# A change to a kernel

A Trainium2 kernel in raw Bass. Each change is traced through the code before it is run; then its result is given, and at the end why.

## The inputs

From the reference program:

~~~python
D_MODEL = 1024
BATCH = 1
SEQ = 256
DEPTH = 2
D_MIX = D_MODEL
HEAD_DIM = 64
RET_HEADS = 4
RET_WIDTH = RET_HEADS * HEAD_DIM
RET_CHUNK = 128
ROPE_BASE = 10000.0
NSA_HEADS = 8
NSA_KV_HEADS = 2
NSA_GROUP = NSA_HEADS // NSA_KV_HEADS
NSA_WIDTH = NSA_HEADS * HEAD_DIM
NSA_KV_WIDTH = NSA_KV_HEADS * HEAD_DIM
CMP_LEN = 32
CMP_STRIDE = 16
SEL_LEN = 64
N_SELECT = 16
WINDOW = 512
NSA_QBLOCK = 64
N_BRANCH = 3
FORCE_SCORE = 1.0e4
LRU_WIDTH = D_MIX - RET_WIDTH - NSA_WIDTH
LRU_BLOCKS = 4
LRU_BLOCK_DIM = LRU_WIDTH // LRU_BLOCKS
CONV_WIDTH = 4
LRU_C = 8.0
DEEPNORM_ALPHA = (2.0 * DEPTH) ** 0.25
DEEPNORM_BETA = (8.0 * DEPTH) ** -0.25
LN_EPS = 1e-5
IN_SIZES = (RET_WIDTH,) * 4 + (NSA_WIDTH,) + (NSA_KV_WIDTH,) * 6 + (NSA_WIDTH, NSA_HEADS * N_BRANCH, LRU_WIDTH, LRU_WIDTH)
D_IN = sum(IN_SIZES)
IN_SPLIT_POINTS = tuple(int(v) for v in np.cumsum(IN_SIZES)[:-1])
DEPTH_2 = 1
GRID_W = 64
CTX_LEN = 256
EPS = 1e-6
MLSTM_HEADS = 4
MLSTM_DH = 128
MLSTM_CHUNK = 128
def setup_inputs(seed=0):
    out = dict(first_inputs(seed))
    for name, value in second_inputs(seed + 1).items():
        if name != "x":
            out[name + "_2"] = value
    return out
def setup_inputs(seed=0):
    import zlib
    import numpy as np
    out = dict(_drawn_inputs(seed))
    spreads = {}
    factors = {'lru_b_a': 8.0,
     'lru_b_x': 8.0,
     'norm_mix_g_2': 3.138,
     'mlstm_norm_g_2': 16.994,
     'attn_q_norm_g_2': 8.0,
     'attn_k_norm_g_2': 8.0,
     'attn_sink_2': 8.0,
     'norm_ffn_g_2': 4.5}
    for name, (base, spread) in spreads.items():
        noise = np.random.default_rng([zlib.crc32(name.encode()), seed]).standard_normal(out[name].shape)
        drawn = base * np.exp(spread * noise) if base else spread * noise
        out[name] = __import__('jax').numpy.asarray(drawn.astype(out[name].dtype))
    for name, factor in factors.items():
        out[name] = (out[name] * factor).astype(out[name].dtype)
    return out
~~~

## The kernel

This version passes the check below. Parts that the changes do not touch are left out, as marked.

~~~python
import concourse.bass as bass
from concourse import mybir
from contextlib import ExitStack
import numpy as np
F32 = mybir.dt.float32
I32 = mybir.dt.int32
U32 = mybir.dt.uint32
ALU = mybir.AluOpType
ACT = mybir.ActivationFunctionType
AX = mybir.AxisListType
P = 128
D = 1024
KC = D // P
S = 256
TT = S // P
# ... lines 16 to 33 left out
NBANK = 6
NACC = 2
EH = 8
TOPK = 16
# ... lines 38 to 40 left out
NDIAG = 8
# ... lines 42 to 69 left out
def constants():
# ... lines 71 to 77 left out
    for h in range(4):
        lg = np.log(1.0 - 2.0 ** (-5.0 - h))
        diff = i[None, :] - i[:, None]
        diag = np.where(diff >= 0, np.exp(np.maximum(diff, 0) * lg), 0.0) * HD ** -0.5
        off = np.exp((diff + P) * lg) * HD ** -0.5
        c[:, C_DECAY + h * P:C_DECAY + (h + 1) * P] = diag
        c[:, C_DECAY + (4 + h) * P:C_DECAY + (5 + h) * P] = off
    half = HD // 2
# ... lines 86 to 92 left out
    for ang, cc, cs in ((ang_a, C_COSA, C_SINA), (ang_b, C_COSB, C_SINB)):
        cos, sin = np.cos(ang), np.sin(ang)
        for t in range(TT):
            r = slice(t * P, (t + 1) * P)
            c[:, cc + t * HD:cc + (t + 1) * HD] = np.concatenate([cos[r], cos[r]], 1)
            c[:, cs + t * HD:cs + (t + 1) * HD] = np.concatenate([-sin[r], sin[r]], 1)
    full = np.full((P, P), NEG)
# ... lines 100 to 103 left out
        at = C_MM + (d * TT + t) * 512
# ... lines 105 to 121 left out
def program(nc, a, out):
# ... lines 123 to 126 left out
    def sem(name):
        if name not in sems:
            sems[name] = ctx.enter_context(nc.semaphore(name))
        return sems[name]
    def sb(name, width, dt=F32):
        return ctx.enter_context(nc.sbuf_tensor(name, [P, width], dt))
    with ctx:
# ... lines 134 to 146 left out
        def take(n, at=None):
            if at is None:
                at = used["a"]
                used["a"] += n
                assert used["a"] <= ARENA, used
            return arena[:, at:at + n]
# ... lines 153 to 178 left out
        psum = [ctx.enter_context(nc.psum_tensor(f"bank{b}", [P, 512], F32)) for b in range(NBANK + NACC)]
# ... lines 180 to 182 left out
        x3 = x[:, :].rearrange("p (t d) -> p t d", t=TT)
# ... lines 184 to 231 left out
        gate_mix = take(D)
        gate_ffn = take(D)
        gate_rows = (gate_mix, gate_ffn)
        assert used["a"] <= early_end
        rt_a = take(512)
        rt_b = take(512)
        aq = take(TT * 512).rearrange("p (t c) -> p t c", t=TT)
        probs2 = take(3 * 512).rearrange("p (j c) -> p j c", j=3)
        probs2T = take(2 * 512).rearrange("p (j c) -> p j c", j=2)
        hl = take(TT * D).rearrange("p (t d) -> p t d", t=TT)
        mqT = take(MH * S).rearrange("p (h s) -> p h s", h=MH)
        mo_t = take(TT * 512).rearrange("p (t c) -> p t c", t=TT)
        aqT = take(4 * S).rearrange("p (r s) -> p r s", r=4)
        akT = take(512)
        soft = hl
        softT = arena[:, 9 * D + TT * 512:9 * D + TT * 512 + 2 * D].rearrange("p (j c) -> p j c", j=2)
        aT = take(4 * S).rearrange("p (k s) -> p k s", k=4)
        norm_g = take(512)
        gates = take(8 * 512).rearrange("p (j c) -> p j c", j=8)
        cond.append(gates[:, 6:8, :].rearrange("p j c -> p (j c)").rearrange("p (k c) -> p k c", k=4))
        rows_at = used["a"]
        take(8 * 512)
        rows = [arena[0:8, rows_at + j * 512:rows_at + (j + 1) * 512] for j in range(8)]
        m_lat = aqT.rearrange("p r s -> p (r s)").rearrange("p (t c) -> p t c", t=TT)
        dw = [hT[:, 2 * j:2 * j + 2, 0:S] for j in range(4)], [hl[:, j // 2, (j % 2) * 512:(j % 2 + 1) * 512].rearrange(
            "p (a c) -> p a c", a=2) for j in range(4)]
        mT = mkT[:, 0:2, :].rearrange("p a (b s) -> p (a b) s", b=2)
        g_rows = [g_diag[:, j * 512:(j + 1) * 512] for j in range(2)]
        spread_rows = [arena[:, rows_at + j * 512:rows_at + (j + 1) * 512] for j in (0, 1, 2, 3, 4, 7)] + g_rows
        mrgT = arena[:, ARENA - 2 * D:ARENA].rearrange("p (k s) -> p k s", k=KC)
        gates_t = gates.rearrange("p j c -> p (j c)").rearrange("p (n s) -> p n s", n=16)
        assert used["a"] <= ARENA
        used["a"] = 9 * D
        h2 = take(TT * D).rearrange("p (t d) -> p t d", t=TT)
        pqT = take(16 * S).rearrange("p (l s) -> p l s", l=16)
        score = take(TT * 16 * NKEY).rearrange("p (t l n) -> p t l n", t=TT, l=16)
        cand = take(TOPK * TOPK)
# ... lines 269 to 274 stand in the diff
        best = take(2 * TOPK)
        bexp = take(2 * TOPK)
        bpos = take(TOPK).bitcast(U32)
        bhl = take(2 * TOPK).bitcast(U32)
        fhl = take(2 * TOPK)
        sel1 = take(TOPK)
        sel2 = take(TOPK)
        esum = take(8)
        idx = take(2 * TOPK).bitcast(I32)
        gate_of = take(2 * TOPK)
        dots = take(2 * TOPK)
        g_sq = take(2 * GROUP)
        g_in = take(2 * GROUP)
        g_tanh = take(2 * GROUP)
        g_dot = take(2 * GROUP)
        wcur = take(4 * GROUP)
        diag = take(NDIAG * P).rearrange("p (j c) -> p j c", j=NDIAG)
        pair = ([arena[:, r * 2 * D:(r + 1) * 2 * D] for r in range(3)] + [take(2 * D) for _ in range(3)]
                + [const[:, C_TRIL:C_TRIL + 2 * D]]
                + [wring[:, r * 2 * D:(r + 1) * 2 * D] for r in range(6)]
                + [hT_all[:, r * 2 * D:(r + 1) * 2 * D] for r in range(2)]
                + [pqT.rearrange("p l s -> p (l s)")[:, 0:2 * D]]
                + [const[:, C_TRIL + 2 * D:C_TRIL + 4 * D]]
                + [score[:, 1].rearrange("p l n -> p (l n)")]
# ... lines 299 to 305 stand in the diff
        APART = ROWS - 4
        LEAD = 3
        def values_nth(at):
            return sum(1 for n in range(APART, at + 1) if slot_of[n] == slot_of[at])
        def slots_in(chunk):
            p = place[chunk][0]
            if chunk == ("pq", 0, 2):
                return [7 + 2 * p, QUERY_SLOT]
            return {IN_CONST: [6, 16], IN_ARENA: [1, 2]}.get(p, [7 + 2 * p, 8 + 2 * p])
        LAST_EARLY, QUERY_SLOT, GATES_SLOT, ONCE = 17, 4, 3, 18
        BRANCH_SLOT = 8 + 2 * place[("br", 0, 1)][0]
        freed_by = {n: ("wo2", 1, 1) for n in [5] + slots_in(("wo2", 0, 1))}
        freed_by.update({n: ("wo2", 0, 1) for n in slots_in(("wo2", 0, 0))})
        freed_by.update({n: ("pq", c, 3, 1) for c in (1, 2, 3) for n in slots_in(("pq", 0, c))})
        freed_by.update({n: ("ps", 1, 3) for n in (13, 14, 15)})
        freed_by.update({n: ("bm", 1, 1) for n in (0, BRANCH_SLOT)})
        new_slots = {0: [LAST_EARLY, ONCE, 0, BRANCH_SLOT, GATES_SLOT] + slots_in(("wo2", 0, 0)) + [5] + slots_in(("wo2", 0, 1)),
                     78: slots_in(("pq", 0, 1)), 95: slots_in(("pq", 0, 2)), 112: slots_in(("pq", 0, 3)), 122: [13, 14, 15]}
        slot_of, use_no, last_user, fresh = [], [], {}, []
        for n in range(ROWS):
            fresh += new_slots.get(n, [])
            if n == 70:
                last_score = last_user.pop(LAST_EARLY)
            if fresh:
                r = fresh.pop(0)
            else:
                r = min(last_user, key=last_user.get)
            slot_of.append(r)
            use_no.append(sum(1 for q in slot_of[:-1] if q == r))
            if r != ONCE:
                last_user[r] = n
        sub = hT[:, :, 0:S].rearrange("p k (j n) -> p k j n", j=2)
        pieces = {}
        plan = [(1, ("head1",))] + [(row, ("q", 1, n + 1, 0)) for n, row in enumerate((3, 5, 7))] + [(9, ("ps", 0, 1)), (11, ("pT", 1))]
        plan += [(row, ("q", 2, n, 0)) for n, row in enumerate((13, 17, 21, 25))] + [(29, ("ps", 0, 2))]
        plan += [(row, ("q", 0, n, 1)) for n, row in enumerate((15, 19, 23, 27))]
# ... lines 342 to 349 left out
        def filler(group):
            return pieces.get(starts[group] + sizes[group] - 1, [])
        assert sum(len(filler(g)) for g in range(len(sizes))) == len(plan)
# ... lines 353 to 355 left out
        for h in range(2, TT * EH):
# ... lines 357 to 360 left out
        u_row, v_row = [p[:, 0:D] for p in pair], [p[:, D:2 * D] for p in pair]
# ... lines 362 to 400 left out
        jobs = {}
# ... lines 402 to 406 left out
        def full(eng, name):
            j = jobs[name]
            eng.wait_ge(bank_full[j.bank], j.nth + 1)
            return psum[j.bank]
        def free(ins, name):
            ins.then_inc(bank_free[jobs[name].bank], 1)
        def taken(eng, name):
            j = jobs[name]
            eng.wait_ge(bank_free[j.bank], j.nth + 1)
# ... lines 416 to 446 left out
        def _(pe):
            def job(name, kind="rot"):
# ... lines 449 to 451 left out
                jobs[name] = Done(bank, nth)
                if nth:
                    pe.wait_ge(bank_free[bank], nth)
                return psum[bank]
            def finish(ins, name):
                ins.then_inc(bank_full[jobs[name].bank], 1)
# ... lines 458 to 500 left out
            def idle_products():
                pe.wait_ge(sem("zeros"), 1)
                zeros = cmp_pad.rearrange("p t h n -> p (t h n)")
                for cols in (256, 256, 256, 128):
                    pe.matmul(psum[NBANK + 1][:, 0:cols], zeros[:, 0:P], zeros[:, 0:cols], start=True, stop=True)
            idle_products()
            for layer in range(DEPTH):
                L = layer
                xin = xT if L else x_in
                def x_columns(t):
                    pe.wait_ge(sem("x_next"), TT * (L - 1) + t + 1)
                    for half in range(2):
                        transposes(("xT", L, t, half),
                                   [x3[:, t, (4 * half + j) * P:(4 * half + j + 1) * P] for j in range(4)])
# ... lines 515 to 570 left out
                for n, name in enumerate(("lr", "li")):
                    bank = job((name, L))
                    for b in range(2):
                        for s in range(2):
                            r = slice(s * HD, (s + 1) * HD)
# ... lines 576 to 602 left out
                for t in range(TT):
                    two = [job(("nc", L, t, g)) for g in range(2)]
                    for h in range(4):
                        for g in range(2):
                            r = slice(g * HD, (g + 1) * HD)
# ... lines 608 to 613 left out
                for j, (s, t) in enumerate(((0, 0), (0, 1), (1, 1))):
                    two = [job(("rs", L, j, odd)) for odd in range(2)]
                    for n in range(2):
                        for odd in range(2):
                            r = slice(odd * HD, (odd + 1) * HD)
# ... lines 619 to 638 left out
                def nsa_scores(p):
                    t, r = rounds[p]
                    nk = (t + 1) * P
                    for g in range(2):
                        half = slice(g * HD, (g + 1) * HD)
# ... lines 644 to 653 left out
                def nsa_values(p):
# ... lines 655 to 657 left out
                    bank = psum[jobs[("no", L, t)].bank]
# ... lines 659 to 661 left out
                    for n in range(last + 1):
                        for g in range(2):
                            half = slice(g * HD, (g + 1) * HD)
                            if n == 0:
                                n_of = slice(CMP_P * g, CMP_P * g + CMP_N)
# ... lines 667 to 768 left out
            def attn_scores(p):
                t, r = rounds[p]
                for g in range(2):
                    half = slice(g * HD, (g + 1) * HD)
# ... lines 773 to 802 left out
            def attn_values(p):
# ... lines 804 to 806 left out
                bank = psum[jobs[("ao", t)].bank]
                for g in range(2):
                    taken(pe, ("aT_", 2 * p + g))
                for s in range(4):
                    for g in range(2):
                        half = slice(g * HD, (g + 1) * HD)
# ... lines 813 to 868 left out
            def mlstm_values(i):
# ... lines 870 to 872 left out
                bank = psum[jobs[("mo", t)].bank]
# ... lines 874 to 943 left out
            def queries(c, b, t):
# ... lines 945 to 947 left out
                if c == 2:
                    if (b, t) == (0, 0):
                        for part in range(2):
                            pe.wait_ge(sem(f"in_pq2_{part}"), 16)
                    low, high = [pair[n].rearrange("p (k c) -> p k c", k=4) for n in slots_in(("pq", 0, 2))]
                    bank = job(("pq", c, b, t))
                    for k in range(KC):
                        ins = pe.matmul(bank[:, 0:P], (low if k < 4 else high)[:, k % 4, b * P:(b + 1) * P],
                                        xT[:, k, t * P:(t + 1) * P], start=(k == 0), stop=(k == KC - 1))
                    finish(ins, ("pq", c, b, t))
                    return
                w = weights(("pq", 0, c)).rearrange("p (k c) -> p k c", k=KC)
                finish(project_t(job(("pq", c, b, t)), 0, w, b * P, xT[:, :, t * P:(t + 1) * P], P), ("pq", c, b, t))
                if t and b == 3:
                    w_used(("pq", 0, c), ("pq", c, b, t))
            def key_scores_of(t, c):
                for b in range(4):
                    taken(pe, ("pq", c, b, t))
                key_scores(t, c)
            branch("ba", aT, 1, 1)
            w_used(("br", 0, 0), ("ba", 1, 1))
            latent_transposes(0)
            taken(pe, ("mT", 0))
            branch("bm", mT, 0, 0)
            branch("bm", mT, 1, 0)
            latent_transposes(1)
            out_rows(0, 0)
            out_rows(1, 0)
            taken(pe, ("mT", 1))
            branch("bm", mT, 0, 1)
            modulated_transposes(0)
            first_head()
            branch("bm", mT, 1, 1)
            rows_back(0)
            out_rows(0, 1)
            out_rows(1, 1)
            for t in range(TT):
                sums_of = [job(("pv", t, half), "rot" if t else "acc") for half in range(2)]
                for n in range(EH * TOPK):
                    at = t * EH * TOPK + n
                    pe.wait_ge(sem("diag_ready"), at + 1)
                    if at >= APART:
                        pe.wait_ge(sem(f"values_full{slot_of[at]}"), 16 * values_nth(at))
                    for half in range(2):
                        ins = pe.matmul(sums_of[half][:, :], diag[:, at % NDIAG, :], v_row[slot_of[at]][:, half * 512:(half + 1) * 512],
                                        start=(n == 0), stop=(n == EH * TOPK - 1), skip_group_check=True)
                        if n == EH * TOPK - 1 and half == 0:
                            finish(ins, ("pv", t, 0))
                    ins.then_inc(sem("row_used"), 1)
                    if at + 1 == ROWS or group_of[at + 1] != group_of[at]:
                        for piece in filler(group_of[at]):
                            if piece[0] == "head1":
                                head_queries(1)
                                queries(1, 0, 0)
                                head_scores(1)
                            elif piece[0] == "q":
                                queries(*piece[1:])
                            elif piece[0] == "h2":
                                rows_back(1)
                            elif piece[0] == "pT":
                                modulated_transposes(1)
                            else:
                                key_scores_of(*piece[1:])
        @block.sync
        def _(sp):
            x_at = w_at = 0
            for n, (x_to, w_to) in enumerate(FIRST):
                if x_to > x_at:
                    x_part = slice(x_at * S, x_to * S)
                    sp.dma_start(x[:, x_part], a["xT"][:, x_part]).then_inc(sem(f"in_xT{n}"), 16)
                w_part = slice(w_at * 512, w_to * 512)
                sp.dma_start(slot(("w1", 0, 1))[:, w_part], a["w1"][0, 1][:, w_part]).then_inc(sem(f"w_first{n}"), 16)
                x_at, w_at = x_to, w_to
            for chunk in loads:
                s, nth = place[chunk]
                if chunk == ("wo2", 0, 1):
                    sp.wait_ge(sem("mlstm_mu"), MH)
                elif chunk == ("w2", 0, 2):
                    sp.wait_ge(sem("y_lru"), DEPTH)
                elif chunk == ("pq", 0, 0):
                    full(sp, ("mo", 1))
                elif chunk == ("pq", 0, 2):
                    low, high = slots_in(chunk)
                    taken(sp, ("ba", 1, 1))
                    sp.dma_start(pair[high], a["pq"][2][:, 2 * D:4 * D]).then_inc(sem("in_pq2_1"), 16)
                    full(sp, ("bm", 0, 1))
                    sp.dma_start(pair[low], a["pq"][2][:, 0:2 * D]).then_inc(sem("in_pq2_0"), 16)
                    continue
                elif chunk == ("pq", 0, 3):
# ... lines 1037 to 1047 left out
                if chunk == ("ada", 0, 2):
                    full(sp, ("ng", 0, 3))
                    sp.dma_start(x3, a["x"].rearrange("(t p) d -> p t d", p=P)).then_inc(sem("in_x"), 16)
                kind, L, c = chunk
                dst = slot(chunk)
                if chunk == ("w1", 0, 1):
                    continue
# ... lines 1055 to 1061 left out
                    if L:
                        sp.wait_ge(sem("x_next"), TT * L)
                    for j, name in enumerate(("ln_g", "ln_b")):
                        sp.dma_start(ln_gb[:, j, :], a[name][L:L + 1, :].to_broadcast([P, D])).then_inc(sem("in_ln"), 16)
                    if L == DEPTH - 1:
                        sp.dma_start(hc_x, a["ctx"].rearrange("(t p) d -> p t d", p=P)).then_inc(sem("in_ctx"), 16)
                if chunk == ("w1", 0, 0):
                    sp.dma_start(par[:, :], a["par"]).then_inc(sem("in_const"), 16)
                    sp.dma_start(const[:, :], a["const"]).then_inc(sem("in_const"), 16)
                if chunk == ("w1", 0, 2):
                    sp.dma_start(sink, a["sink"].to_broadcast([P, 8])).then_inc(sem("in_small"), 16)
                    sp.dma_start(qk_g[:, 0, :], a["q_g"].to_broadcast([P, HD])).then_inc(sem("in_small"), 16)
                    sp.dma_start(qk_g[:, 1, :], a["k_g"].to_broadcast([P, HD])).then_inc(sem("in_small"), 16)
                    for j in range(2):
                        sp.dma_start(cond[j], a["cond"][j:j + 1, :].to_broadcast([P, D]).rearrange("p (k c) -> p k c", k=4)
                                     ).then_inc(sem("in_cond"), 16)
                if chunk == ("pq", 0, 0):
                    sp.dma_start(hT[:, :, 0:S], a["sk"].rearrange("p (k c) -> p k c", k=KC)).then_inc(sem("in_sk"), 16)
                if chunk == ("w2", 0, 6):
                    for n, (m, adds) in enumerate(((2, 2), (5, 3))):
                        sp.wait_ge(sem("ada_bias"), adds)
                        sp.dma_start(scratch[n:n + 1, :].rearrange("o (k p) -> p (o k)", p=P), modT[:, m, :, 0],
                                     allow_slow_non_contiguous=True).then_inc(sem("gate_out"), 16)
                    sp.wait_ge(sem("gate_rows"), 1)
                    full(sp, ("fc",))
                    for d in range(2):
                        sp.dma_start(scratch[2 + 2 * d:4 + 2 * d, :].rearrange("a (b c) -> (a b) c", b=2),
                                     rows[5 + d][4 * d:4 * d + 4, :]).then_inc(sem("keys_out"), 16)
                    sp.wait_ge(sem("gate_out"), 32)
                    for n in range(2):
                        sp.dma_start(gate_rows[n], scratch[n:n + 1, :].to_broadcast([P, D])).then_inc(sem("gates_in"), 16)
                    sp.wait_ge(sem("keys_out"), 32)
                    for h in range(MH):
                        for d in range(2):
                            row = scratch[2 + 2 * d + h // 2:3 + 2 * d + h // 2, (h % 2) * 512:(h % 2 + 1) * 512]
                            sp.dma_start(spread_rows[2 * h + d], row.to_broadcast([P, 512])).then_inc(sem(f"key_rows{h}"), 16)
                if chunk == ("w2", 0, 3):
                    sp.wait_ge(sem("x_next"), TT * DEPTH)
                    sp.dma_start(norm_g, a["norm_g"].to_broadcast([P, 512])).then_inc(sem("in_norm_g"), 16)
# ... lines 1101 to 1107 stand in the diff
        def _(act):
            def link(ins, name, counts={}):
                counts[name] = counts.get(name, 0) + 1
                ins.then_inc(sem(name), 1)
                act.wait_ge(sem(name), counts[name])
            def copy(dst, src, scale=1.0):
                return act.activation(dst, src, ACT.Copy, scale=scale)
            def values_and_gates(tt):
                bank = full(act, ("akv", tt))
                copy(akv[:, tt, :], bank[:, 0:256])
                free(copy(gate_tok[:, tt, :], bank[:, 256:GATED]), ("akv", tt))
            def modulated(name, t, half, shift, j, at):
                bank = full(act, (name, t, half))
                for b in range(4):
                    k = 4 * half + b
                    ins = act.activation(hT[:, k, at + t * P:at + (t + 1) * P], bank[:, b * P:(b + 1) * P], ACT.Identity,
                                         scale=modT[:, shift + 1, k, j:j + 1], bias=modT[:, shift, k, j:j + 1])
                    if name == "pT" and t == 0 and b < 3:
                        ins.then_inc(sem(f"pT_columns{half}"), 1)
                free(ins, (name, t, half))
            def context(n):
                if n < 4:
                    bank = full(act, ("mkc", n))
                    free(copy(mkT[:, n, 0:S], bank[:, 0:S], K_SCALE), ("mkc", n))
                elif n < 8:
                    tt, half = divmod(n - 4, 2)
                    bank = full(act, ("mvc", n))
                    free(copy(mv[:, tt, half * S:(half + 1) * S], bank[:, 0:S]), ("mvc", n))
            def branch_gate(n):
                if n == 12:
                    act.wait_ge(sem("ada_used"), 12)
                bank = full(act, ("gate", n))
                free(act.activation(gates[:, n // 2, (n % 2) * S:(n % 2 + 1) * S], bank[:, 0:S], ACT.Tanh, scale=0.5), ("gate", n))
            for L in range(DEPTH):
                for t, half in ((0, 0), (0, 1), (1, 0)) if L else ():
                    bank = full(act, ("xT", L, t, half))
                    free(copy(xT[:, 4 * half:4 * half + 4, t * P:(t + 1) * P], bank[:, :].rearrange("p (j s) -> p j s", j=4)),
                         ("xT", L, t, half))
# ... lines 1146 to 1257 left out
            for t in range(TT):
                act.wait_ge(sem("x_next"), TT * (DEPTH - 1) + t + 1)
                act.activation(hl[:, t, :], x3[:, t, :], ACT.Square, accum_out=sumsq[:, 2 + t:3 + t]).then_inc(sem("rms_sq"), 1)
# ... lines 1261 to 1353 left out
            def x1_squares(t):
                act.wait_ge(sem("x1"), t + 1)
                act.activation(h2[:, t, :], x3[:, t, :], ACT.Square, accum_out=sumsq[:, t:t + 1]).then_inc(sem("rms_sq"), 1)
# ... lines 1357 to 1390 left out
            for g, size in enumerate(sizes):
                two = slice((g % 2) * GROUP, (g % 2) * GROUP + size)
# ... lines 1393 to 1399 left out
                for r in range(size):
                    if at + r >= NDIAG:
                        act.wait_ge(sem("row_used"), at + r + 1 - NDIAG)
                    w = (g % 4) * GROUP + r
                    act.activation(diag[:, (at + r) % NDIAG, :], ident, ACT.Copy, scale=wcur[:, w:w + 1]).then_inc(sem("diag_ready"), 1)
                if g == 0:
                    x1_squares(1)
                for piece in filler(g - 1) if g else []:
# ... lines 1408 to 1418 left out
                    else:
                        if piece == ("ps", 1, 0):
                            act.wait_ge(sem("row_used"), last_score + 1)
# ... lines 1422 to 1426 left out
        def _(dve):
            counts = {}
            def link(ins, name="dve_step"):
                counts[name] = counts.get(name, 0) + 1
                ins.then_inc(sem(name), 1)
                dve.wait_ge(sem(name), counts[name])
            def tt(o, p, q, op):
                return dve.tensor_tensor(o, p, q, op)
# ... lines 1435 to 1519 left out
            def rms_end(dst, t):
                root_back()
                link(ts(dst[:, t, :], x3[:, t, :], rstd[:, 0:1], ALU.mult), "h_rows")
# ... lines 1523 to 1525 left out
            for L in range(DEPTH):
# ... lines 1527 to 1561 left out
                for late in range(2):
                    to = slice(late * HD, (late + 1) * HD)
                    for g in range(2):
                        r = slice(g * HD, (g + 1) * HD)
# ... lines 1566 to 1650 left out
                def layer_norm(t):
# ... lines 1652 to 1659 left out
                    link(stt(x3[:, t, :], z[:, t, :], rstd[:, 0:1], ln_gb[:, 1, :], ALU.mult, ALU.add), "x_next")
# ... lines 1661 to 1688 left out
                def first_rows(q):
# ... lines 1690 to 1692 left out
                    c = slice(q * S, (q + 1) * S)
                    free(stt(z[:, 0, c], x3[:, 0, c], ALPHA, bank[:, 0:S], ALU.mult, ALU.add), ("wq", L, q))
# ... lines 1695 to 1734 left out
                for half in range(2):
                    bank = full(dve, ("wo", L, half))
                    c = slice(half * 512, (half + 1) * 512)
                    free(stt(z[:, 1, c], x3[:, 1, c], ALPHA, bank[:, :], ALU.mult, ALU.add), ("wo", L, half))
# ... lines 1739 to 1790 left out
            def attn_max(p):
                t, r = rounds[p]
                for g in range(2):
                    h = 4 * g + r
                    bank = full(dve, ("as", 2 * p + g))
                    edge, m = (slice(3 * P, 4 * P), C_TRIL) if t == 0 else (slice(2 * P, 3 * P), C_TRIU)
# ... lines 1797 to 1926 left out
            def out_rows(half, t):
                c = slice(half * 512, (half + 1) * 512)
# ... lines 1929 to 1931 left out
                gated = scaled if t else rt_a
                free(stt(gated, bank[:, :], 0.5, gate_mix[:, c], ALU.mult, ALU.mult), ("wo2", half, t))
                taken(dve, ("wo2", half, t))
                link(tt(x3[:, t, c], x3[:, t, c], gated, ALU.add), "x1" if half else "dve_step")
# ... lines 1936 to 1948 left out
            def choose(head, part):
                s, e = head % 2, (head % 2) * 4
                t, h = divmod(head, EH)
                top = best[:, s * TOPK:(s + 1) * TOPK]
                first, second = score[:, t, 2 * h, :], score[:, t, 2 * h + 1, :]
                a8, a16 = slice(0, 8), slice(8, TOPK)
                b8, b16 = slice(TOPK, TOPK + 8), slice(TOPK + 8, 2 * TOPK)
                if part:
# ... lines 1957 to 1959 left out
                if part == 0:
                    step(dve.max(tops[:, a8], first))
                    step(dve.max(tops[:, b8], second))
                elif part == 1:
                    step(dve.max_index(topi[:, a8], tops[:, a8], first))
                    step(dve.match_replace(work_a, tops[:, a8], first, -3e38))
                elif part == 2:
                    step(dve.max_index(topi[:, b8], tops[:, b8], second))
                    step(dve.match_replace(work_b, tops[:, b8], second, -3e38))
                elif part == 3:
                    step(dve.max(tops[:, a16], work_a))
                    step(dve.max(tops[:, b16], work_b))
                elif part == 4:
                    step(dve.max_index(topi[:, a16], tops[:, a16], work_a))
                    step(dve.max_index(topi[:, b16], tops[:, b16], work_b))
                elif part == 5:
# ... lines 1976 to 1978 left out
                elif part == 6:
                    step(dve.max(top[:, a8], cand))
                elif part == 7:
# ... lines 1982 to 1984 left out
                elif part == 8:
                    step(dve.max(top[:, a16], work))
                elif part == 9:
# ... lines 1988 to 1990 left out
                elif part == 10:
                    step(ts(bhl[:, 0:TOPK], bpos, 4, ALU.logical_shift_right))
                    step(ts(bhl[:, TOPK:2 * TOPK], bpos, TOPK - 1, ALU.bitwise_and))
                elif part == 11:
                    step(dve.tensor_copy(fhl, bhl))
                elif part == 12:
# ... lines 1997 to 1999 left out
                elif part == 13:
# ... lines 2001 to 2003 left out
                elif part == 14:
# ... lines 2005 to 2008 left out
            def first_eight():
                n = TOPK // 2
                first, second = full(dve, ("ps0", 0, 0))[:, 0:P], psum[jobs[("ps0", 0, 1)].bank][:, 0:P]
                a8, b8 = slice(0, n), slice(TOPK, TOPK + n)
# ... lines 2013 to 2031 left out
                for b in range(2):
                    dve.sem_inc(bank_free[jobs[("ps0", 0, b)].bank], 1)
            def decode(lo, done, side=TOPK, known=0):
                n = TOPK // 2
                k = slice(lo, lo + n)
                pair_of = lambda buf: buf.rearrange("p (a k) -> p a k", a=2)[:, :, k]
                hots = [b[:, lo * side:(lo + n) * side].rearrange("p (k a) -> p k a", k=n) for b in (hot, hot_b)]
                iota = const[:, C_IOTA:C_IOTA + side]
                settle()
                step(ts(bhl[:, k], bpos[:, k], 4 if side == TOPK else 3, ALU.logical_shift_right))
                step(ts(bhl[:, TOPK + lo:TOPK + lo + n], bpos[:, k], side - 1, ALU.bitwise_and))
                settle()
                step(dve.tensor_copy(pair_of(fhl), pair_of(bhl)))
                settle()
                for j in range(2):
                    step(tt(hots[j], every(fhl[:, j * TOPK + lo:j * TOPK + lo + n], side, 2), every(iota, n), ALU.is_equal))
                settle()
                for j in range(2):
                    step(tt(hots[j], hots[j], every(topf[:, j * TOPK:j * TOPK + side], n), ALU.mult))
                settle()
                for j, sel in enumerate((sel1, sel2)):
                    step(dve.tensor_reduce(sel[:, k], hots[j], AX.X, ALU.add))
                settle()
                k = slice(lo + known, lo + n)
                stt(idx[:, k], sel1[:, k], float(NKEY), sel2[:, k], ALU.mult, ALU.add).then_inc(sem(done), 1)
            def choice_weights(head):
                s, e = (head % 2) * TOPK, (head % 2) * 4
                dve.wait_ge(sem("top_exp"), head + 1)
                step(dve.reciprocal(esum[:, e + 2:e + 3], esum[:, e + 1:e + 2]))
                settle()
                step(ts(gate_of[:, s:s + TOPK], bexp[:, s:s + TOPK], esum[:, e + 2:e + 3], ALU.mult, 0.5, ALU.mult))
            def weigh(head):
                t, s = head // EH, head % 2
                if head == EH:
                    for half in range(2):
                        taken(dve, ("h2", 1, half))
                due = []
                for r in range(TOPK):
                    at = head * TOPK + r
                    g = group_of[at]
                    slot_r = slot_of[at]
                    dve.wait_ge(sem(f"row_full{slot_r}"), 16 * (use_no[at] + 1))
                    dve.tensor_tensor_reduce(out=u_row[slot_r], in0=u_row[slot_r], in1=h2[:, t, :], scale=1.0, scalar=0.0, op0=ALU.mult,
                                             op1=ALU.add, accum_out=dots[:, s * TOPK + r:s * TOPK + r + 1]).then_inc(sem("dots"), 1)
                    if r == 12 and head == EH:
                        result(0)
                    if at == 4:
                        rms_begin(sumsq[:, 1:2], 6)
                    if at == 6:
                        rms_end(h2, 1)
                    due += choice_at.get(at, [])
                    if at + 1 < ROWS and group_of[at + 1] == g:
                        if at != starts[g]:
                            for which, part in due:
                                choose(which, part)
                            due = []
                        continue
                    size = sizes[g]
                    two = slice((g % 2) * GROUP, (g % 2) * GROUP + size)
                    four = slice((g % 4) * GROUP, (g % 4) * GROUP + size)
                    these = slice(s * TOPK + r + 1 - size, s * TOPK + r + 1)
                    dve.wait_ge(sem("dots"), at + 1)
                    tt(g_dot[:, two], dots[:, these], gate_of[:, these], ALU.mult).then_inc(sem("gelu_dot"), 1)
                    dve.wait_ge(sem("gelu_sq"), g + 1)
                    stt(g_in[:, two], g_sq[:, two], GELU_C, dots[:, these], ALU.add, ALU.mult).then_inc(sem("gelu_in"), 1)
                    for which, part in due:
                        choose(which, part)
                    due = []
                    dve.wait_ge(sem("gelu_tanh"), g + 1)
                    stt(wcur[:, four], g_tanh[:, two], 1.0, g_dot[:, two], ALU.add, ALU.mult).then_inc(sem("w_ready"), 1)
                    if at == 1:
                        out_rows(1, 1)
                if head + 1 < TT * EH:
                    choice_weights(head + 1)
            def result(t):
                for half in range(2):
                    c = slice(half * 512, (half + 1) * 512)
                    if half == 0:
                        full(dve, ("pv", t, 0))
# ... lines 2111 to 2117 stand in the diff
            merge(1, 1)
            for part in (3, 4, 5):
                choose(0, part)
            settle()
            step(dve.match_replace(work, best[:, 0:8], cand, -3e38))
            ts(esum[:, 0:1], best[:, 0:1], -1.0, ALU.mult).then_inc(sem("top_neg"), 1)
            for part in (8, 9):
                choose(0, part)
            decode(TOPK // 2, "idx_ready")
            out_rows(0, 1)
            choice_weights(0)
            for half in range(2):
                taken(dve, ("h2", 0, half))
            for head in range(TT * EH):
                weigh(head)
            result(1)
        @block.gpsimd
        def _(pool):
            asked = [0]
            def root(cols):
                asked[0] += 1
                pool.wait_ge(sem("var_ready"), asked[0])
                pool.tensor_tensor(rstd[:, 0:cols], var[:, 0:cols], half8[:, 0:cols], ALU.pow).then_inc(sem("root_done"), 1)
            pool.wait_ge(sem("in_const"), 32)
            for cols in (4, 4, 1, 1):
                root(cols)
            root(2)
            pool.wait_ge(sem("root_done"), asked[0])
            pool.dma_start(ctx_scratch.rearrange("o (t p) -> p (o t)", p=P), rstd[:, 0:TT],
                           allow_slow_non_contiguous=True).then_inc(sem("ctx_root_out"), 16)
            pool.dma_start(hT[:, :, 0:S], a["ctxT"]).then_inc(sem("in_ctxT"), 16)
            pool.wait_ge(sem("ctx_root_out"), 16)
            pool.dma_start(ctx_root, ctx_scratch.to_broadcast([P, S])).then_inc(sem("ctx_root"), 16)
            for cols in (4, 4, 1, 1):
                root(cols)
            for cols in (1, 1, 8, 8, 8, 4, 4, 1):
                root(cols)
            for head in range(TT * EH):
                if head:
                    pool.wait_ge(sem("idx_ready"), head + 1)
                else:
                    pool.wait_ge(sem("idx_best"), 1)
                for r in range(TOPK):
                    at = head * TOPK + r
                    if at == 1:
                        pool.wait_ge(sem("idx_first"), 1)
                    if at == TOPK // 2:
                        pool.wait_ge(sem("idx_ready"), 1)
                    here = slot_of[at]
                    if at == 11:
                        root(1)
                    if use_no[at]:
                        pool.wait_ge(sem("row_used"), max(n for n in range(at) if slot_of[n] == here) + 1)
                    elif here == GATES_SLOT:
                        taken(pool, ("bm", 1, 1))
                    elif here in freed_by:
                        full(pool, freed_by[here])
                    s = (head % 2) * TOPK + r
                    if at < APART:
                        pool.indirect_dma_start(out=pair[here], out_offset=None, in_=a["peer_uv"],
                                                in_offset=bass.IndirectOffsetOnAxis(ap=idx[:, s:s + 1], axis=0)
                                                ).then_inc(sem(f"row_full{here}"), 16)
                        continue
                    pool.indirect_dma_start(out=u_row[here], out_offset=None, in_=a["peer_uv"],
                                            in_offset=bass.IndirectOffsetOnAxis(ap=idx[:, s:s + 1], axis=0)
                                            ).then_inc(sem(f"row_full{here}"), 16)
                    for n in ([at - LEAD] if at < ROWS - 1 else range(at - LEAD, ROWS)):
                        if n >= APART:
                            s = n % (2 * TOPK)
# ... lines 2187 to 2192 stand in the diff
def layout(i):
    f = {k: np.asarray(v) for k, v in i.items()}
    at = np.cumsum([0, 256, 256, 256, 256, 512, 128, 128, 128, 128, 128, 128, 512, 24, 256, 256])
    rq, rk, rv, rg, nq, nkc, nvc, nks, nvs, nkw, nvw, ng, ngl, lx, lg = [np.arange(p, q) for p, q in zip(at[:-1], at[1:])]
    pairs = nq.reshape(2, 4, HD).transpose(1, 0, 2).ravel()
    ng_pairs = ng.reshape(2, 4, HD).transpose(1, 0, 2).ravel()
    order = np.concatenate([lx, lg, rq, rk, pairs, nkc, nvc, nks, nkw, rv, rg, ng_pairs])
    out_rows = np.concatenate([np.arange(256), 256 + np.arange(512).reshape(2, 4, HD).transpose(1, 0, 2).ravel(), np.arange(768, 1024)])
    a = {"x": f["x"][0], "const": constants()}
    a["xT"] = np.ascontiguousarray(a["x"].T.reshape(KC, P, S).transpose(1, 0, 2)).reshape(P, -1)
    a["w1"] = np.stack([pack(f["w_in"][l][:, order], 6) for l in range(DEPTH)])
    a["w1b"] = np.stack([pack(f["w_in"][l][:, np.concatenate([nvs, nvw, ngl])], 1)[0] for l in range(DEPTH)])
    cw = f["nsa_cmp_w"].reshape(DEPTH, 2, 2, CMP_S, HD, HD).transpose(0, 2, 4, 1, 3, 5)
    a["cmp"] = np.ascontiguousarray(cw).reshape(DEPTH, P, -1)
    a["wo"] = np.stack([pack(f["w_out"][l][out_rows], 2) for l in range(DEPTH)])
    a["ln_g"], a["ln_b"] = f["ln_g"], f["ln_b"]
    par = np.zeros((P, V_END), np.float32)
    for l in range(DEPTH):
        c = V_LRU + l * 16
        for b in range(2):
            r = slice(b * P, (b + 1) * P)
            par[:, c + 4 * b:c + 4 * b + 4] = f["lru_conv_w"][l][:, r].T
            for j, name in enumerate(("lru_conv_b", "lru_b_a", "lru_b_x", "lru_lambda")):
                par[:, c + 8 + 2 * j + b] = f[name][l][r]
        for b in range(2):
            c = V_POS + (l * 2 + b) * CMP_L
            pos = f["nsa_cmp_pos"][l, b].T
            par[:, c:c + CMP_L] = np.concatenate([pos, pos], 0)
        for n, name in enumerate(("lru_w_a", "lru_w_x")):
            for b in range(2):
                c = V_WG + ((l * 2 + n) * 2 + b) * HD
                par[:, c:c + HD] = f[name][l][2 * b:2 * b + 2].reshape(P, HD)
    mg = f["b_mgates_2"][0].reshape(2, 2, MH)
    par[0:8, V_MG] = mg[:, 0].ravel()
    par[0:8, V_MG + 1] = mg[:, 1].ravel()
    par[:, V_ADA:V_GMIX] = f["b_ada_2"][0].reshape(6 * KC, P).T
    par[:, V_GMIX:V_GFFN] = f["norm_mix_g_2"][0].reshape(KC, P).T
# ... lines 2230 to 2236 left out
    at = np.cumsum([0, 512, 512, 512, 512, 16, 512, 128, 128, 1024, 1024])
# ... lines 2238 to 2252 left out
def kernel(**inputs):
# ... lines 2254 to 2258 left out
    out = nc.dram_tensor("result", (S, D), F32, kind="ExternalOutput").ap()
    program(nc, a, out)
    r = run_bass_kernel_spmd(nc, [{k + "_in": v for k, v in arrays.items()}], core_ids=[0])
    return r.results[0]["result"].reshape(1, S, D)
~~~

## The check

Each version is built for the chip and then run in the instruction-level simulator with its race detector on. The run must end, and the outputs must be finite and agree with the reference within bounds. A version can fail by a data race, a semaphore race, a deadlock, NaN or inf, wrong values, a read of memory that it has not written, or a refusal by the build. The simulator fills memory that was never written with NaN and refuses most reads of bytes that still belong to an earlier tile. The race detector takes semaphore waits and drains, with what follows from them, as order. Queue order serves between TensorE's matmuls and transposes, except in the row-tile case below; on another engine it does not order a compute instruction's write after an earlier compute instruction's read, whatever the distance. It also counts as data races, when nothing orders them, two engines on one PSUM bank and 32-partition quadrant, reads included; two matmuls from different row tiles of one tiling mode into one bank and quadrant; and two Pool instructions in which different Q7 cores both read or both write the same 16 partitions, the cores being counted from each operand's start partition. A wait on an engine's compute instruction covers its earlier compute instructions. Most reads of SBUF or PSUM bytes last written under another tensor's name are refused, padding included.

## Change 1, to the kernel above

~~~diff
--- before.py
+++ after.py
@@ -269,6 +269,7 @@
         hot, hot_b = rt_b[:, 0:TOPK * TOPK], rt_b[:, TOPK * TOPK:2 * TOPK * TOPK]
         work, work_a, work_b = rt_a[:, 0:TOPK * TOPK], rt_a[:, 2 * NKEY:3 * NKEY], rt_a[:, 3 * NKEY:4 * NKEY]
         scaled = take(512)
+        last_scaled = take(512)
         tops = take(2 * TOPK)
         topi = take(2 * TOPK).bitcast(U32)
         topf = take(2 * TOPK)
@@ -299,7 +300,8 @@
                 + [pqT.rearrange("p l s -> p (l s)")[:, 2 * D:4 * D]])
         assert len(pair) == SLOTS
         ROWS = TT * EH * TOPK
-        sizes = [2] * (ROWS // 2 - 1) + [1, 1]
+        SINGLES = 8
+        sizes = [2] * ((ROWS - SINGLES) // 2) + [1] * SINGLES
         starts = [sum(sizes[:n]) for n in range(len(sizes))]
         group_of = [g for g, n in enumerate(sizes) for _ in range(n)]
         assert len(group_of) == ROWS
@@ -1101,7 +1103,10 @@
             for t in range(TT):
                 for half in range(2):
                     c = slice(half * 512, (half + 1) * 512)
-                    sp.wait_ge(sem("result"), 2 * t + half + 1)
+                    if (t, half) == (1, 0):
+                        sp.wait_ge(sem("added"), 1)
+                    else:
+                        sp.wait_ge(sem("result"), 3 if t else half + 1)
                     sp.dma_start(out[t * P:(t + 1) * P, c], x3[:, t, c]).then_inc(sem("stored"), 16)
             sp.wait_ge(sem("stored"), 16 * 2 * TT)
         @block.scalar
@@ -2111,7 +2116,10 @@
                     else:
                         dve.wait_ge(sem("row_used"), (t + 1) * EH * TOPK)
                     bank = psum[jobs[("pv", t, half)].bank]
-                    free(tt(scaled, bank[:, :], gate_ffn[:, c], ALU.mult), ("pv", t, half))
+                    into = last_scaled if (t, half) == (1, 0) else scaled
+                    free(tt(into, bank[:, :], gate_ffn[:, c], ALU.mult), ("pv", t, half))
+                    if (t, half) == (1, 0):
+                        continue
                     taken(dve, ("pv", t, half))
                     link(tt(x3[:, t, c], x3[:, t, c], scaled, ALU.add), "result")
             first_eight()
@@ -2187,6 +2195,8 @@
                             pool.indirect_dma_start(out=v_row[slot_of[n]], out_offset=None, in_=a["peer_uv"],
                                                     in_offset=bass.IndirectOffsetOnAxis(ap=idx[:, s:s + 1], axis=0),
                                                     element_offset=D).then_inc(sem(f"values_full{slot_of[n]}"), 16)
+            taken(pool, ("pv", 1, 0))
+            pool.tensor_tensor(x3[:, 1, 0:512], x3[:, 1, 0:512], last_scaled, ALU.add).then_inc(sem("added"), 1)
 def pack(w, n):
     k = w.shape[0] // P
     return np.ascontiguousarray(w.reshape(k, P, n, -1).transpose(2, 1, 0, 3)).reshape(n, P, -1)
~~~

### Trace

1. The hunks, in order.
 - `last_scaled = take(512)` adds 2 KiB per partition and moves each later `take` up 512 columns: `tops` to `wcur`, `diag`, and `pair[3..5]`.
 - `sizes` becomes 124 twos and 8 ones. This touches `starts`, `group_of`, and the per-group semaphores.
 - The SP store loop waits for `added` at (1,0) and otherwise for `result` 1, 2, 3.
 - `result(1)` half 0 writes `last_scaled`, frees the bank and skips its add.
 - Pool waits for that bank's release, adds into `x3[:, 1, 0:512]`, and increments `added`.

2. Arena offsets. `rt_a` and `rt_b` outlive the reset to `9 * D`, and `softT` at `9*D + TT*512` fits `aq` starting at 9216. With four mLSTM heads, the first layout gives `hl` 12800, `mqT` 14848, `aqT` 16896, `aT` 18432, `norm_g` 19456, `gates` 19968..24064 and rows 24064..28160. In the second layout `h2` starts at 9216, `pqT` at 11264, `score` at 15360, `cand` at 19456 and `scaled` at 19712..20224; these stay. `last_scaled` is 20224..20736. With GROUP at 2 the small buffers move from 20224..20624 to 20736..21136, `diag` to 21136..22160, and slots 3, 4, 5 to 22160, 24208, 26256, ending at 28304.

3. Does it fit? `take` asserts against ARENA, whose value is in left-out lines. The first layout already needs 28160 and the new one 28304, which is 576 bytes more. The printed lines neither show a refusal nor exclude one.

4. Does slot 4 now reach `mrgT`, the last 2048 columns of the arena? Slot 5 is the last 2048 columns taken and ends at or below ARENA, so slot 4 ends at or below ARENA − 2048. There is no overlap, and slot 5 keeps its wait `("wo2", 1, 1)`.

5. Do the other moved buffers land on live bytes? Slot 3 covers gates 22160..24064 plus 144 columns of `rows[0]`; Pool waits `taken(pool, ("bm", 1, 1))`, and rows belong to the earlier mLSTM. Slot 4 leaves gates entirely and now touches part of `rows[4]`, an mLSTM key row. Its SP load follows `taken(sp, ("ba", 1, 1))`, and `("pq", 0, 0)` waits for `("mo", 1)`; the load order is left out, but the dependency predates the move.

6. `first_eight()` runs before `merge(1, 1)`. Could its moved buffers overwrite gates that merge still needs? The most exposed case is bm using gate pieces 0..7: half 1 is pieces 4..7, beginning at 20992. Piece 4 for t=1 is columns 21120..21248. `idx` ends at 21048 and `dots` at 21112, so the writes of `first_eight` stay below 21120. They touch piece 3, consumed with half 0, and piece 4 for t=0. PE issues `branch("bm", mT, 1, 0)` and the t=0 output rows well before `first_head`, and `ps0` depends on those rows through `x1`. The region from 21120 (`g_tanh`, `g_dot`, `wcur`, `diag`) is first used in `weigh`, after `merge(1, 1)`. The body of merge is left out; nothing printed makes a conflict.

7. Groups: 124·2 + 8 = 256. Group 0 is rows 0,1; group 62 is rows 124,125; group 123 is rows 246,247; groups 124..131 are rows 248..255. Fillers sit at group-end rows; printed ones such as 1, 13 and 29 are odd and below 248, so their group ends are unchanged. Above 248 every row ends a group, so the sum assertion cannot lose a piece.

8. Do singles break a ring? For group 124, `two` is columns 0..1 of the ring and `four` starts at 0. `these` with size 1 at r=8 is column `s*16+8`, right for row 248. `wcur` for g reuses g−4: DVE waits `gelu_tanh` ≥ g+1, and ACT's tanh g follows the diag copies of g−1, so the reads are covered. `g_dot` of g−2 was read before `w_ready` of g−2, for which ACT waited before tanh g−1, for which DVE waited. `diag` is indexed by row with `row_used` ≥ row−7, independent of size. At row 255, `row_used` 248 is required, which precedes group 124's second single. No cycle appears.

9. The APART rows: `u_row` of 252..255 is gathered alone, then all four `v_row` gathers are issued at row 255. DVE needs only `row_full` for row 252, and PE waits for `values_full`. The slot's earlier user was awaited by `row_used`. Singles do not make Pool wait on anything new before these gathers.

10. Results. `result(0)` at row 140 (head 8, r=12) gives counts 1 and 2. `result(1)` half 0 waits `full`, writes `last_scaled`, and increments `bank_free`; half 1 waits `row_used` 256, multiplies into `scaled`, waits for its own bank and adds, giving 3. `scaled` was last read in the add of `result(0)`, whose link DVE awaited. SP requires 1, 2, `added` 1, then 3, all reached.

11. Pool's new add. Its wait is `bank_free[bank] >= nth + 1` for `("pv", 1, 0)`, incremented by the DVE multiply that wrote `last_scaled`. Could another increment meet the value? PE waits `bank_free` ≥ nth before starting the job, so the earlier ones are in, and no later job is printed after the t=1 sums. The wait also covers earlier DVE work: the `x3[:, 1]` adds of `out_rows`, and via `rms_sq` ACT's square read.

12. Is that operand legal and unshared? Both inputs and the output are fp32 SBUF of shape [128, 512]; the PSUM read stays on DVE, matching the Trainium skill's rule that GpSimd cannot access PSUM. DVE concurrently writes columns 512..1023 of t=1, which are disjoint. All Pool operands start at partition 0, so each core keeps its own 16 partitions. SP reads columns 0..511 only after `added`, which the skill says fires when the writes have landed.

13. `last_scaled` bytes were gate pieces 1 and 2, consumed by DVE merges long before and ordered by many awaited semaphores. The name is a view of the one arena tensor, and all 512 columns are written before Pool reads them.

14. Weighing: no certain fault was found. The unseen risks are ARENA's size and the gate layout in merge. The riskiest new access is Pool's read-modify-write of `x3[:, 1, 0:512]`, closed by `taken(pool, ("pv", 1, 0))`, with SP held by `sem("added")`. The forecast is a pass.

Verdict before the run: it passes the check (chance of passing: 77 in 100).

### Result

The version passed the check. It also gave the right result on a Trainium2 chip.

## Why change 1 passed

A near version failed with a data race:

~~~text
PsumBankConflict: PSUM bank conflict (core 0): DVE READ(bank3) and the earlier PE WRITE(bank3) both use PSUM bank 3, partitions 0-31, and nothing orders them: the earlier instruction is PE instruction #2572 and engine DVE is only synchronized with PE instructions through #2571.
Prior Instruction I-3563 :  PE Matmult out=[dt.float32@bank3_set+256:[[512, 128], [1, 256]]] in=[dt.float32@arena_set+1280:[[28540, 128], [1, 256]], dt.float32@arena_set+21520:[[28540, 128], [1, 128]]] start_tensor_calc=False stop_tensor_calc=True tile_size=(128, 128) tile_position=(0, 0)  update:S[last_part]++1
[cut]
~~~

From that version to this one (the hunks that bear on the fault; 7 others are left out):

~~~diff
--- before.py
+++ after.py
@@ -990,11 +991,4 @@
                     if at >= APART:
                         pe.wait_ge(sem(f"values_full{slot_of[at]}"), 16 * values_nth(at))
-                    if at == ROWS - 1:
-                        for part in range(4):
-                            ins = pe.matmul(sums_of[part // 2][:, part % 2 * QUARTER:(part % 2 + 1) * QUARTER], diag[:, at % NDIAG, :],
-                                            v_row[slot_of[at]][:, part * QUARTER:(part + 1) * QUARTER],
-                                            start=False, stop=True, skip_group_check=True)
-                            ins.then_inc(sem("last_part"), 1)
-                        continue
                     for half in range(2):
                         ins = pe.matmul(sums_of[half][:, :], diag[:, at % NDIAG, :], v_row[slot_of[at]][:, half * 512:(half + 1) * 512],
@@ -2115,23 +2109,18 @@
                 if head + 1 < TT * EH:
                     choice_weights(head + 1)
-            def first_result():
+            def result(t):
                 for half in range(2):
                     c = slice(half * 512, (half + 1) * 512)
                     if half == 0:
-                        full(dve, ("pv", 0, 0))
+                        full(dve, ("pv", t, 0))
                     else:
-                        dve.wait_ge(sem("row_used"), EH * TOPK)
-                    bank = psum[jobs[("pv", 0, half)].bank]
-                    free(tt(scaled, bank[:, :], gate_ffn[:, c], ALU.mult), ("pv", 0, half))
-                    taken(dve, ("pv", 0, half))
-                    link(tt(x3[:, 0, c], x3[:, 0, c], scaled, ALU.add), "result")
-            def last_result():
-                for part in range(4):
-                    c = slice(part * QUARTER, (part + 1) * QUARTER)
-                    here = slice(part % 2 * QUARTER, (part % 2 + 1) * QUARTER)
-                    dve.wait_ge(sem("last_part"), part + 1)
-                    bank = psum[jobs[("pv", 1, part // 2)].bank]
-                    link(tt(scaled[:, here], bank[:, here], gate_ffn[:, c], ALU.mult))
-                    tt(x3[:, 1, c], x3[:, 1, c], scaled[:, here], ALU.add).then_inc(sem("last_result"), 1)
+                        dve.wait_ge(sem("row_used"), (t + 1) * EH * TOPK)
+                    bank = psum[jobs[("pv", t, half)].bank]
+                    into = last_scaled if (t, half) == (1, 0) else scaled
+                    free(tt(into, bank[:, :], gate_ffn[:, c], ALU.mult), ("pv", t, half))
+                    if (t, half) == (1, 0):
+                        continue
+                    taken(dve, ("pv", t, half))
+                    link(tt(x3[:, t, c], x3[:, t, c], scaled, ALU.add), "result")
             first_eight()
             merge(1, 1)
~~~

The easiest place to break is the tail, where DVE empties the last sums while PE is still finishing. In `result(1)` the half-0 read follows `full(dve, ("pv", t, 0))`, raised by the last matmul into that half's bank. The only matmul left then writes `sums_of[1]`, another bank, and DVE reads that one after `row_used` reaches 256.

The near version split row 255 into four 256-column matmuls. Parts 0 and 1 share `sums_of[0]`, but DVE read part 0 at `last_part` 1. The message's write is `bank3_set+256` with moving operand `arena_set+1280`. That is slot 0's value half (1024) plus 256, so it is part 1. DVE was synchronized through PE #2571, and #2572 was still free to write. The columns are disjoint but the bank and quadrants are the same. The deciding rule is in the check and the message, and the Trainium skill's PSUM page agrees: guard by bank and quadrant, not by address.

The new Pool add waits on `taken(pool, ("pv", 1, 0))`, incremented by the DVE multiply that fills `last_scaled`. SP stores that half only after `sem("added")`. DVE's own add covers the other 512 columns.

The trace in hindsight. Steps 10 and 11 decided it, by following the half-0 release from DVE to Pool and then to SP. They did not ask whether DVE's half-0 read shares a bank with PE's remaining half-1 write. In the near version the bank was shared with PE's remaining write to the same half, and that broke it.

Step 8 is false in "precedes group 124's second single". Group 124 holds only row 248, and `row_used` 248 is row 247's, in group 123.

Step 3's doubt closes from the message: the arena row is 28540 columns, and 28304 fits. Its `diag` operand at 21520, less 7·128, gives the old start 20624 of step 2. Steps 6, 8 and 11 leaned on left-out lines for merge, ACT's tanh order and the `rms_sq` wait.

To carry over. When the draining of a final PSUM sum is split into finer pieces, check that no piece is read while a later matmul still writes the same bank and quadrant, even at other columns. When part of the work moves to another engine, follow its semaphore from the producing write to the store.
